# A change to a kernel

A Trainium2 kernel in Tile for eight cores. Each change is traced through the code before it is run; then its result is given, and at the end why.

## The inputs

From the reference program:

~~~python
D_MODEL = 1024
BATCH = 1
SEQ = 512
DEPTH = 2
N_A = DEPTH // 2
N_B = DEPTH - N_A
PLE_DIM = 256
SSM_WIDTH = D_MODEL
SSM_GROUP = 16
SSM_GROUPS = SSM_WIDTH // SSM_GROUP
SSM_STATE = 64
SSM_CHUNK = 128
DT_MIN = 0.001
DT_MAX = 0.1
HEAD_DIM = 64
V_DIM = 2 * HEAD_DIM
N_HEADS = D_MODEL // V_DIM
ATTN_WIDTH = N_HEADS * V_DIM
Q_BLOCK = 128
REL_BUCKETS = 32
REL_MAX_EXACT = REL_BUCKETS // 2
REL_MAX_DIST = 128
EPS = 1e-6
NEG_INF = -1e30
kernel_name = "yoco_s5_diffattn_hybrid"
_drawn_inputs = setup_float32
def setup_float32(seed: int = 0) -> dict:
    key = jax.random.key(0)
    ks = iter(jax.random.split(key, 40))
    def nrm(shape, std):
        return jax.random.normal(next(ks), shape, jnp.float32) * std
    def gain(shape):
        return 1.0 + nrm(shape, 0.02)
    E, G, P, C = SSM_WIDTH, SSM_GROUPS, SSM_STATE, SSM_GROUP
    inp = {}
    inp['x'] = nrm((BATCH, SEQ, D_MODEL), 1.0)
    inp['p'] = nrm((DEPTH, BATCH, SEQ, PLE_DIM), 1.0)
    inp['a_norm_g'] = gain((N_A, D_MODEL))
    inp['a_w_in'] = nrm((N_A, D_MODEL, 2 * E), D_MODEL ** -0.5)
    inp['a_lam_re'] = -0.5 + nrm((N_A, G, P), 0.01)
    inp['a_lam_im'] = jnp.float32(math.pi) * jnp.arange(P, dtype=jnp.float32) + nrm((N_A, G, P), 0.01)
    inp['a_log_dt'] = jax.random.uniform(next(ks), (N_A, G), jnp.float32, math.log(DT_MIN), math.log(DT_MAX))
    inp['a_b_re'] = nrm((N_A, G, P, C), (2 * C) ** -0.5)
    inp['a_b_im'] = nrm((N_A, G, P, C), (2 * C) ** -0.5)
    inp['a_c_re'] = nrm((N_A, G, C, P), 0.5)
    inp['a_c_im'] = nrm((N_A, G, C, P), 0.5)
    inp['a_d'] = nrm((N_A, E), 1.0)
    inp['a_w_glu'] = nrm((N_A, E, 2 * E), E ** -0.5)
    inp['a_w_out'] = nrm((N_A, E, D_MODEL), E ** -0.5)
    inp['kv_norm_g'] = gain((D_MODEL,))
    inp['w_k'] = nrm((D_MODEL, N_HEADS * 2 * HEAD_DIM), D_MODEL ** -0.5)
    inp['w_v'] = nrm((D_MODEL, N_HEADS * V_DIM), D_MODEL ** -0.5)
    inp['k_norm_g'] = gain((HEAD_DIM,))
    inp['b_norm_g'] = gain((N_B, D_MODEL))
    inp['b_w_in'] = nrm((N_B, D_MODEL, N_HEADS * 2 * HEAD_DIM + ATTN_WIDTH), D_MODEL ** -0.5)
    inp['b_q_norm_g'] = gain((N_B, HEAD_DIM))
    inp['b_lam_q1'] = nrm((N_B, HEAD_DIM), 0.1)
    inp['b_lam_k1'] = nrm((N_B, HEAD_DIM), 0.1)
    inp['b_lam_q2'] = nrm((N_B, HEAD_DIM), 0.1)
    inp['b_lam_k2'] = nrm((N_B, HEAD_DIM), 0.1)
    inp['b_subln_g'] = gain((N_B, V_DIM))
    inp['b_w_out'] = nrm((N_B, ATTN_WIDTH, D_MODEL), ATTN_WIDTH ** -0.5)
    inp['rel_bias'] = nrm((REL_BUCKETS, N_HEADS), 0.5)
    inp['ple_w_proj'] = nrm((DEPTH, PLE_DIM, D_MODEL), 0.5 * PLE_DIM ** -0.5)
    inp['ple_w_gate'] = nrm((DEPTH, D_MODEL, D_MODEL), D_MODEL ** -0.5)
    return inp
def setup_float32(seed=0):
    import zlib
    import numpy as np
    out = dict(_drawn_inputs(seed))
    spreads = {}
    factors = {'a_norm_g': 7.872,
     'a_lam_re': 8.0,
     'kv_norm_g': 5.733,
     'k_norm_g': 8.0,
     'b_norm_g': 5.893,
     'b_q_norm_g': 8.0,
     'b_lam_q1': 5.462,
     'b_lam_k1': 8.0,
     'b_subln_g': 8.0}
    for name, (base, spread) in spreads.items():
        noise = np.random.default_rng([zlib.crc32(name.encode()), seed]).standard_normal(out[name].shape)
        drawn = base * np.exp(spread * noise) if base else spread * noise
        out[name] = __import__('jax').numpy.asarray(drawn.astype(out[name].dtype))
    for name, factor in factors.items():
        out[name] = (out[name] * factor).astype(out[name].dtype)
    return out
def setup_inputs():
    return {k: jnp.asarray(v).astype(jnp.bfloat16) for k, v in setup_float32(0).items()}
~~~

## The kernel

This version passes the check below. Parts that the changes do not touch are left out, as marked.

~~~python
import math
import ml_dtypes
import numpy as np
import concourse.bass as bass
import concourse.tile as tile
from concourse import mybir
from concourse.replica_groups import PhysicalAddress, get_dma_mask_from_physical, logical_to_physical_core_id
F32 = mybir.dt.float32
F16 = mybir.dt.float16
BF = mybir.dt.bfloat16
A = mybir.AluOpType
AF = mybir.ActivationFunctionType
AX = mybir.AxisListType
GROUPS = [list(range(8))]
EPS = 1e-6
LAM_INIT = 0.8 - 0.6 * math.exp(-0.3)
TWO_PI = 6.283185
def input_shard_spec():
    s = ("core_a", "core_b", "hbm")
    return {
        "x": (None, s, None),
        "p": (None, None, s, None),
# ... lines 23 to 34 left out
def _bucket(rel):
    n = max(rel, 0)
    if n < 16:
        return n
    nf = np.float32(n)
    v = np.log(nf / np.float32(16)) / np.float32(math.log(128 / 16)) * np.float32(16)
    return min(16 + int(np.float32(v)), 31)
def _consts():
# ... lines 43 to 46 left out
    for x in range(640):
        rel = 511 - x
        if rel >= 0:
            oh[_bucket(rel), x] = 1
        else:
            oh[32, x] = 1
    sel = np.zeros((2, 8, 4, 128), np.float32)
# ... lines 54 to 57 left out
def kernel(tc, ins, outs):
    nc = tc.nc
    out = outs[0]
    V, S, G, PE, SP = nc.vector, nc.scalar, nc.gpsimd, nc.tensor, nc.sync
# ... lines 62 to 67 left out
    with ExitStack() as es:
        sb = es.enter_context(tc.sbuf_pool(name="sb", bufs=1))
        rot = es.enter_context(tc.sbuf_pool(name="rot", bufs=2))
        ps = es.enter_context(tc.psum_pool(name="ps", bufs=4))
        psS = es.enter_context(tc.psum_pool(name="psS", bufs=1))
        dr = es.enter_context(tc.tile_pool(name="dr", bufs=1, space=bass.MemoryType.DRAM))
        es.enter_context(nc.allow_non_contiguous_dma(reason="small parameter layouts"))
        es.enter_context(nc.allow_low_precision(reason="fp16 activations"))
        def bank(name, shape=None, dt=F32):
            return ps.tile(shape or [128, 512], dt, name=name, tag="b")
        ET = mybir.EngineType
# ... lines 79 to 82 left out
        AG = dict(repeat="R p f -> S p R f")
        A2A = dict(rearrange="R p S f -> S p R f")
        def open_(dsts, stream):
            cm = tc.collective(replica_groups=GROUPS, shared_outs=dsts, sems=len(dsts), stream=stream)
            return cm, cm.__enter__(), dsts
        def push(opened, first, srcs, **kw):
            cm, cc, dsts = opened
            these = list(zip(dsts[first:], srcs, cc.sems[first:]))
            incs = [cc.remote_dma_broadcast_einops(d, s_, remote_sem=rs, **kw) for d, s_, rs in these]
            for (d, _, rs), inc in zip(these, incs):
                cc.wait_inc(rs, inc, acquire=[d])
        def send_(opened, srcs, between=None, **kw):
            cm, cc, dsts = opened
            incs = []
            for d, s_, rs in zip(dsts, srcs, cc.sems):
                if incs and between:
                    between()
                incs.append(cc.remote_dma_broadcast_einops(d, s_, remote_sem=rs, **kw))
            for d, rs, inc in zip(dsts, cc.sems, incs):
                cc.wait_inc(rs, inc, acquire=[d])
            cm.__exit__(None, None, None)
        xt0 = sb.tile([128, 2, 8, 4, 64], F16, name="xt0")
        yallt = sb.tile([128, 2, 8, 256], F16, name="yallt")
        yall = [yallt[:, h] for h in range(2)]
        y2a = sb.tile([128, 8, 64], F16, name="y2a")
        xallt = sb.tile([128, 4, 8, 2, 64], F16, name="xallt")
        xall = [xallt[:, i] for i in range(4)]
        stall = sb.tile([128, 8, 2, 64], F16, name="stall")
        o2a = sb.tile([128, 8, 64], F16, name="o2a")
        V1 = sb.tile([16, 128], BF, name="V1")
        ldt = sb.tile([4, 2], BF, name="ldt")
        cst = sb.tile([128, 73], F32, name="cst")
        bt = sb.tile([128, 2, 4, 16], BF, name="bt")
        ct_n = sb.tile([128, 2, 64], BF, name="ct_n")
        xo = sb.tile([64, 1024], BF, name="xo")
        idb = sb.tile([128, 128], BF, name="idb")
        SP.dma_start(out=xo[:], in_=ins["x"][0])
        S.dma_start(out=idb[:], in_=id_d[:, :])
        SP.dma_start(out=V1[0:4, :], in_=ins["a_lam_re"][0].rearrange("(q g) p -> q (g p)", g=2))
        SP.dma_start(out=V1[4:8, :], in_=ins["a_lam_im"][0].rearrange("(q g) p -> q (g p)", g=2))
        S.dma_start(out=V1[8:16, :], in_=ins["a_norm_g"][0].rearrange("(k p) -> k p", p=128))
        G.dma_start(out=ldt[:], in_=ins["a_log_dt"][0, :].rearrange("(q g) -> q g", g=2))
        G.dma_start(out=cst[:], in_=cst_d[:, :])
        c0 = open_([xt0[:, h].rearrange("p r k t -> p r (k t)") for h in range(2)], "c0")
        pid = SP.partition_id()
        wuz = sb.tile([128, 8, 2, 128], BF, name="wuz", tag="wa")
# ... lines 129 to 135 left out
        wproj = sb.tile([128, 2, 2, 1024], BF, name="wproj")
        V2 = sb.tile([20, 128], BF, name="V2")
        rb = sb.tile([33, 1], BF, name="rb")
        lv = sb.tile([1, 4, 64], BF, name="lv")
# ... lines 140 to 148 left out
        dum = sb.tile([128, 1], F32, name="dum")
        V.memset(dum[:], 1.0)
        dum2 = sb.tile([128, 1], F32, name="dum2")
        def preload(f):
            S.activation(dum2[:], dum[:], f)
        preload(AF.Exp)
        W = sb.tile([128, 2, 9, 2, 16, 4], F16, name="W")
        KB = sb.tile([128, 8, 128], F16, name="KB")
        XW = sb.tile([128, 2, 8, 4, 2, 16], F16, name="XW")
        id16 = sb.tile([128, 128], F16, name="id16")
        ones = sb.tile([128, 128], BF, name="ones")
        bones = sb.tile([128, 128], BF, name="bones")
        k64 = sb.tile([1, 128], BF, name="k64")
# ... lines 162 to 164 left out
        wm = sb.tile([128, 512], BF, name="wm")
        V.memset(wm[:], 0.0)
        V.memset(ones[:], 1.0)
        V.memset(k64[:], 64.0)
        mgc = sb.tile([128, 2], F32, name="mgc")
# ... lines 170 to 173 left out
        S4 = [psS.tile([128, 512], F32, name=f"S4{i}", tag=f"S4{i}") for i in range(4)]
        wbank = [S4[0][:]]
        def warm(n):
            for _ in range(n):
                PE.matmul(wbank[0], lhsT=ones[:], rhs=wm[:], start=True, stop=True)
        ncst = cst[:, 0:9]
        mcst = cst[:, 9:73]
        ssx = sb.tile([64, 1], F32, name="ssx")
        rsx = sb.tile([64, 1], F32, name="rsx")
        junk = rot.tile([128, 1024], BF, name="junk", tag="big")
        xn = sb.tile([64, 1024], F16, name="xn")
        ldw = sb.tile([4, 2, 64], BF, name="ldw")
        V.tensor_copy(ldw[:], ldt[:].unsqueeze(2).to_broadcast([4, 2, 64]))
        V.scalar_tensor_tensor(junk[0:64, :], xo[:], 1.0, xo[:], A.mult, A.mult, accum_out=ssx[:])
        vps = bank("vps", [128, 20], BF)
        warm(3)
        PE.transpose(vps[:, 0:16], V1[:], idb[0:16, 0:16])
        PE.transpose(vps[:, 16:20], ldw[:].rearrange("q g p -> q (g p)"), idb[0:4, 0:4])
        warm(6)
        pv = sb.tile([128, 20], F32, name="pv")
        V.tensor_copy(pv[:], vps[:])
        V.tensor_copy(id16[:], idb[:])
        lr, li, g_a, ld = pv[:, 0:4], pv[:, 4:8], pv[:, 8:16], pv[:, 16:20]
        dt_ = sb.tile([128, 4], F32, name="dt_")
        S.activation(dt_[:], ld, AF.Exp)
        aa = sb.tile([128, 4], F32, name="aa")
        th = sb.tile([128, 4], F32, name="th")
        na = sb.tile([128, 9, 4], F32, name="na")
        mg = sb.tile([128, 9, 4], F32, name="mg")
        MAGIC = 12582912.0
        angS = sb.tile([128, 2, 36], F32, name="angS")
        rndS = sb.tile([128, 2, 36], F32, name="rndS")
# ... lines 206 to 208 left out
        hvx = sb.tile([64, 1], F32, name="hvx")
        ntx = sb.tile([64, 1], F32, name="ntx")
# ... lines 211 to 220 left out
        V.scalar_tensor_tensor(rsx[:], ntx[:], 1.5, rsx[:], A.add, A.mult)
        V.tensor_tensor(angS[:], angS[:], rndS[:], A.subtract)
        V.scalar_tensor_tensor(ntx[:], rsx[:], rsx[:], hvx[:], A.mult, A.mult)
        S.activation(mg[:], na[:], AF.Exp)
        preload(AF.Sin)
        scS = sb.tile([128, 2, 36], F32, name="scS")
        S.activation(scS[:], angS[:], AF.Sin, scale=TWO_PI)
        t8 = sb.tile([128, 4], F32, name="t8")
        t8r = sb.tile([128, 4], F32, name="t8r")
        G.tensor_scalar(t8[:], th[:], 8.0, None, A.mult)
        G.tensor_scalar(t8r[:], t8[:], MAGIC, -MAGIC, A.add, A.add)
        G.tensor_tensor(t8[:], t8[:], t8r[:], A.subtract)
        ang = sb.tile([128, 2, 256], F32, name="ang")
        rnd = sb.tile([128, 2, 256], F32, name="rnd")
# ... lines 235 to 241 left out
        fm = sb.tile([128, 8, 4], F32, name="fm")
# ... lines 243 to 249 left out
        pw = sb.tile([128, 2, 36], F32, name="pw")
# ... lines 251 to 255 left out
        pws = sb.tile([128, 3, 9, 4], F16, name="pws")
        xh0 = [sb.tile([128, 4, 64], F16, name=f"xh0{h}") for h in range(2)]
        xtp = [bank(f"xtp{h}", [128, 4, 64], F16) for h in range(2)]
        for k in range(8):
            PE.transpose(xtp[k // 4][:, k % 4], xn[:, k * 128 : (k + 1) * 128], id16[0:64, 0:64])
        warm(3)
        V.tensor_tensor(
            xh0[0][:], xtp[0][:], g_a[:, 0:4].unsqueeze(2).to_broadcast([128, 4, 64]), A.mult
        )
        for k in range(4):
            S.mul(xh0[1][:, k], xtp[1][:, k], g_a[:, 4 + k : 5 + k])
        S.mul(pws[:, 0], Ar, 1.0 / 64)
        S.mul(pws[:, 1], Ai, -1.0 / 64)
        S.mul(pws[:, 2], Ar, -1.0 / 64)
        V.tensor_scalar(nr, Ar[:, 1], -1.0, None, A.add)
        V.tensor_tensor(f2, Ai[:, 1], li, A.mult)
# ... lines 272 to 274 left out
        V.tensor_tensor(f1, f1, f2, A.add)
        V.tensor_tensor(f3, f3, f4, A.subtract)
        V.scalar_tensor_tensor(fr, f1, 64.0, den, A.mult, A.mult)
        V.scalar_tensor_tensor(fi, f3, 64.0, den, A.mult, A.mult)
        R = sb.tile([128, 4, 2, 64], F32, name="R")
        def rot_setup():
            G.tensor_copy(
                R[:].rearrange("p q r k -> p q (r k)"),
                mg[:, 8].unsqueeze(2).to_broadcast([128, 4, 128]),
            )
            G.memset(R[:, :, :, 0:1], 0.0)
            G.tensor_tensor(ang[:, 0], ang[:, 0], rnd[:, 0], A.subtract)
        send_(c0, [xh0[h][:].rearrange("p k t -> p (k t)") for h in range(2)], between=rot_setup, **AG)
        c1 = open_(yall, "c1")
        wg = sb.tile([128, 8, 2, 128], BF, name="wg")
        pt = sb.tile([64, 2, 256], BF, name="pt")
        wout = sb.tile([128, 8, 1024], BF, name="wout", tag="wo")
        wgate = sb.tile([128, 8, 1024], BF, name="wgate", tag="wgt")
        wkv = sb.tile([128, 8, 2, 128], BF, name="wkv")
        wqz = sb.tile([128, 8, 2, 128], BF, name="wqz")
        oh = sb.tile([33, 640], BF, name="oh")
        sel = sb.tile([16, 512], BF, name="sel")
# ... lines 297 to 309 left out
        sc = sb.tile([128, 3, 4, 64], F16, name="sc")
        scf = sc[:].rearrange("p s q k -> p s (q k)")
        ctp = bank("ctp", [128, 2, 128], BF)
        for r in range(2):
            PE.transpose(ctp[0:64, r], ct_n[:, r], idb[:])
            PE.transpose(ctp[64:128, r], ct_n[:, r], idb[:])
        CP = sb.tile([128, 2, 16, 4], BF, name="CP")
        for g2 in range(2):
# ... lines 318 to 326 left out
        gg = sb.tile([128, 7, 8, 4], F32, name="gg")
# ... lines 328 to 331 left out
        V.tensor_tensor(gg[:, 6], Ai[:, 0:8], b8(fr), A.mult)
        V.tensor_tensor(gg[:, 0], gg[:, 3], gg[:, 4], A.subtract)
        V.tensor_tensor(gg[:, 1], gg[:, 5], gg[:, 6], A.add)
        V.tensor_scalar(gg[:, 2], gg[:, 1], -1.0, None, A.mult)
        TX = sb.tile([128, 4, 8, 4, 16], F16, name="TX")
        def cprod(eng, dst, coef, mat, n):
            eng.tensor_tensor(
                dst,
                coef.unsqueeze(3).to_broadcast([128, n, 4, 16]),
                mat.unsqueeze(1).to_broadcast([128, n, 4, 16]),
                A.mult,
            )
        def cadd(eng, dst, T, r):
            for g2 in range(2):
                pr = slice(64 * g2, 64 * g2 + 64)
                eng.tensor_tensor(
                    dst[pr, r, :, :, g2].rearrange("p n q c -> p (n q) c"),
                    T[pr, 2 * r].rearrange("p n q c -> p (n q) c"),
                    T[pr, 2 * r + 1].rearrange("p n q c -> p (n q) c"),
                    A.add,
                )
        XS = sb.tile([128, 2, 8, 128], F16, name="XS")
        def xs_transpose(xp, r, n0, n1):
            for n in range(n0, n1):
                PE.transpose(xp[:, n - n0], XW[:, r, n].rearrange("p q g c -> p (q g c)"), id16[:])
        def wprod(eng, dst, coef, mat):
            eng.tensor_tensor(
                dst,
                coef.unsqueeze(2).to_broadcast([128, 9, 16, 4]),
                mat.unsqueeze(1).to_broadcast([128, 9, 16, 4]),
                A.mult,
            )
        def wadd(eng, r):
            for g2 in range(2):
                pr = slice(64 * g2, 64 * g2 + 64)
                eng.tensor_tensor(
                    W[pr, r, :, g2].rearrange("p n c q -> p n (c q)"),
                    TW[pr, 2 * r].rearrange("p n c q -> p n (c q)"),
                    TW[pr, 2 * r + 1].rearrange("p n c q -> p n (c q)"),
                    A.add,
                )
        TW = sb.tile([128, 4, 9, 16, 4], F16, name="TW", tag="wb")
# ... lines 374 to 382 left out
        wprod(V, TW[:, 2], pws[:, 2], CP[:, 1])
        warm(4)
        pu = bank("pu")
        def pu_half(h):
            for k in range(4 * h, 4 * h + 4):
                PE.matmul(pu[:], lhsT=wuz[:, k, 0], rhs=xt0[:, k // 4, :, k % 4], start=k == 0, stop=k == 7)
        u = sb.tile([128, 8, 64], F16, name="u")
        pu_half(0)
        xp0 = bank("xp0", [128, 8, 128], F16)
        xs_transpose(xp0, 0, 0, 8)
        S.copy(XS[:, 0], xp0[:])
        pu_half(1)
        V.tensor_copy(u[:], pu[:].rearrange("p (k j) -> p j k", j=8))
        xp1 = [bank(f"xp1{h}", [128, 4, 128], F16) for h in range(2)]
        for h in range(2):
            xs_transpose(xp1[h], 1, 4 * h, 4 * h + 4)
# ... lines 399 to 402 left out
        for r in range(2):
            for j in range(8):
                for q in range(4):
                    rows = slice(32 * q, 32 * q + 32)
                    PE.matmul(
                        S4[q][:, r * 64 : r * 64 + 64],
                        lhsT=XS[rows, r, 7 - j],
                        rhs=u[rows, j],
# ... lines 411 to 413 left out
        Sv = sb.tile([128, 4, 2, 64], F16, name="Sv")
        for q in range(4):
            S.copy(Sv[:, q].rearrange("p r k -> p (r k)"), S4[q][:, 0:128])
        preload(AF.Gelu_apprx_tanh)
        P1 = sb.tile([128, 4, 2, 64], F16, name="P1")
        P2 = sb.tile([128, 4, 2, 64], F16, name="P2")
        gt = sb.tile([128, 4, 2, 64], F16, name="gt")
        H = sb.tile([128, 4, 2, 64], F16, name="H")
        Q1 = sb.tile([128, 4, 2, 64], F16, name="Q1")
        Q2 = sb.tile([128, 4, 2, 64], F16, name="Q2")
        def hv(t_, h):
            return t_[:, 2 * h : 2 * h + 2]
        def fl(t_, h):
            return hv(t_, h).rearrange("p q r k -> p (q r k)")
        def rotate(d1, d2, src, h):
            sch = sc[:, :, 2 * h : 2 * h + 2]
            V.tensor_tensor(hv(d2, h)[:, :, 0], hv(src, h)[:, :, 1], sch[:, 0], A.mult)
            V.tensor_tensor(hv(d2, h)[:, :, 1], hv(src, h)[:, :, 0], sch[:, 2], A.mult)
            V.tensor_tensor(
                hv(d1, h), hv(src, h), sch[:, 1].unsqueeze(2).to_broadcast([128, 2, 2, 64]), A.mult
            )
# ... lines 435 to 440 left out
        rotate(Q1, Q2, gt, 0)
        V.tensor_tensor(hv(H, 0), hv(Q1, 0), hv(Q2, 0), A.subtract)
        rotate(Q1, Q2, gt, 1)
        V.tensor_tensor(hv(H, 1), hv(Q1, 1), hv(Q2, 1), A.subtract)
        vp2 = bank("vp2", [128, 20], BF)
        PE.transpose(vp2[:], V2[:], idb[0:20, 0:20])
        pv2 = sb.tile([128, 20], F32, name="pv2")
        S.copy(pv2[:], vp2[:])
        g_kv, g_b = pv2[:, 0:8], pv2[:, 8:16]
        g_sub, g_q, g_k, dcol = (pv2[:, 16 + i : 17 + i] for i in range(4))
        pz = bank("pz")
        def pz_part(k0, k1):
            for k in range(k0, k1):
                PE.matmul(pz[:], lhsT=wuz[:, k, 1], rhs=xt0[:, k // 4, :, k % 4], start=k == 0, stop=k == 7)
        pz_part(0, 5)
        kp = bank("kp", [128, 8, 32])
        for q in range(4):
            for r in range(2):
# ... lines 459 to 469 left out
        did = sb.tile([128, 128], F16, name="did")
        G.tensor_scalar(did[:], id16[:], dcol, None, A.mult)
        G.tensor_tensor(KB[:, 0], KB[:, 0], did[:], A.add)
        tz = sb.tile([128, 512], F32, name="tz", tag="f2a")
        S.activation(tz[:], pz[:], AF.Tanh, scale=0.5)
        yp = bank("yp", [128, 8, 64])
        for tau in range(8):
            PE.matmul(
                yp[:, tau:8], lhsT=KB[:, tau], rhs=u[:, 0 : 8 - tau], start=tau == 0, stop=False,
                skip_group_check=True,
            )
        for q2 in range(2):
            for r in range(2):
                for j in range(8):
                    for q in (2 * q2, 2 * q2 + 1):
                        PE.matmul(
                            yp[32 * q : 32 * q + 32, j, 1:64],
                            lhsT=W[:, r, j + 1, :, :, q].rearrange("p g c -> p (g c)"),
                            rhs=H[:, q, r, 0:63],
                            start=False,
                            stop=(q2 == 1 and r == 1 and j == 7),
                            skip_group_check=True,
                        )
        y = [sb.tile([128, 256], F16, name=f"y{h}") for h in range(2)]
# ... lines 494 to 499 left out
        zz = sb.tile([128, 512], F32, name="zz", tag="f2b")
        V.scalar_tensor_tensor(zz[:], tz[:], 1.0, pz[:], A.add, A.mult)
        def transpose_own(dst, src, n, ident, dt, scale=1.0):
            tp = bank("tpo", [128, n, 64], dt)
            for k in range(n):
                PE.transpose(tp[:, k], src[:, k * 128 : (k + 1) * 128], ident[0:64, 0:64])
            S.mul(dst, tp[:], scale)
        xoT = sb.tile([128, 8, 64], BF, name="xoT")
        transpose_own(xoT[:], xo[:], 8, idb, BF)
        pTt = []
        for l in range(2):
            pT = sb.tile([128, 2, 64], BF, name=f"pT{l}")
            transpose_own(pT[:], pt[:, l], 2, idb, BF, scale=1.0 - 0.5 * l)
            pTt.append(pT)
        pp = sb.tile([128, 8, 64], F16, name="pp")
        ppt = [sb.tile([128, 512], F16, name=f"ppt{l}") for l in range(2)]
        def ple_proj(l):
            pps = bank("pps", [128, 8, 64])
            for c in range(8):
                for k in range(2):
                    PE.matmul(
                        pps[:, c],
                        lhsT=wproj[:, l, k, c * 128 : (c + 1) * 128],
                        rhs=pTt[l][:, k],
                        start=k == 0,
                        stop=k == 1,
                    )
            S.mul(pp[:], pps[:], 0.5)
        def ple_tok(l, o_):
            for k in range(2):
                for a in range(2):
                    PE.matmul(
                        o_[64 * a : 64 * a + 64, :], lhsT=pTt[l][:, k],
                        rhs=wproj[:, l, k, 512 * a : 512 * a + 512], start=k == 0, stop=k == 1,
                    )
            S.mul(ppt[l][:], o_, 0.5 + 0.5 * l)
        warm(3)
        line = sb.tile([128, 640], BF, name="line")
        for h in range(2):
            lp = bank("lp", [128, 320])
            PE.matmul(
                lp[:], lhsT=rb[:].to_broadcast([33, 128]), rhs=oh[:, 320 * h : 320 * h + 320],
                start=True, stop=True,
            )
            S.copy(line[:, 320 * h : 320 * h + 320], lp[:])
# ... lines 545 to 547 left out
        scr = dr.tile([128 * 640], BF, name="scr")
        TB = sb.tile([128, 512], BF, name="TB")
        skew = scr[127 : 127 + 128 * 639].rearrange("(p f) -> p f", f=639)[:, 0:512]
        lp2 = sb.tile([1, 2, 64], F32, name="lp2")
        V.tensor_tensor(lp2[:], lv[:, 0::2], lv[:, 1::2], A.mult)
        lse = sb.tile([1, 2], F32, name="lse")
        V.reduce_sum(lse[:], lp2[:], axis=AX.X)
        gsub = sb.tile([128, 1], F32, name="gsub")
        V.tensor_scalar(gsub[:], g_sub, 0.5 * (1.0 - LAM_INIT), None, A.mult)
        gq8 = sb.tile([128, 1], F32, name="gq8")
        V.tensor_scalar(gq8[:], g_q, 0.125, None, A.mult)
        y2 = sb.tile([128, 8, 64], F16, name="y2")
        y2f = y2[:].rearrange("p s f -> p (s f)")
        for h in range(2):
            pgb = bank("pgb", [128, 256])
            pga = bank("pga", [128, 256])
            for k in range(8):
                PE.matmul(pgb[:], lhsT=wg[:, k, 1], rhs=yall[h][:, k], start=k == 0, stop=k == 7)
            for k in range(8):
                PE.matmul(pga[:], lhsT=wg[:, k, 0], rhs=yall[h][:, k], start=k == 0, stop=k == 7)
            tb = rot.tile([128, 256], F32, name="tb")
# ... lines 569 to 572 left out
        ple_proj(0)
        ple_tok(0, bank("ppk")[:])
        warm(2)
        send_(c2, [y2[:]], **A2A)
        c3 = open_(
# ... lines 578 to 583 left out
        SP.dma_start(out=scr[:].rearrange("(p f) -> p f", f=640), in_=line[:])
        SP.dma_start(out=wkv[:, :, 0, :], in_=ins["w_k"].rearrange("(k p) n -> p k n", p=128))
        bwin = ins["b_w_in"][0].rearrange("(k p) n -> p k n", p=128)
        SP.dma_start(out=wqz[:, :, 0], in_=bwin[:, :, bass.ds(pid * 128, 128)])
        wkvf = sb.tile([128, 8, 2, 128], F16, name="wkvf")
        wqzf = sb.tile([128, 8, 2, 128], F16, name="wqzf", tag="wb")
        def square64(sq, xs, h):
            S.activation(sq[:, 4 * h : 4 * h + 4], xs, AF.Square)
        def sumsq64(sp_, sq, h):
            for c in range(4 * h, 4 * h + 4):
                PE.matmul(sp_[:], lhsT=ones[:], rhs=sq[:, c], start=c == 0, stop=c == 7)
        def meansq64(sp_, name):
            ms = sb.tile([128, 64], F32, name=name + "ms")
            V.tensor_scalar(ms[:], sp_[:], 1.0 / 1024, EPS, A.mult, A.add)
            return ms
        def mm64(o_, w, act, c0, c1):
            for c in range(c0, c1):
                for k in range(8):
                    PE.matmul(
                        o_[:, c - c0],
                        lhsT=w[:, k, c * 128 : (c + 1) * 128],
                        rhs=act[:, k],
                        start=False,
                        stop=k == 7,
                        skip_group_check=True,
                    )
        def layer_tail(res, wo, act, wgt, name, middle):
            x1 = sb.tile([128, 8, 64], F16, name=name + "x1", tag="tx1")
            sq = sb.tile([128, 8, 64], BF, name=name + "sq1", tag="tsq")
            nss = bank(name + "ss", [128, 1])
            for h in range(2):
                cs = slice(4 * h, 4 * h + 4)
                po = bank(name + "po", [128, 4, 64])
                res(po, h)
                mm64(po, wo, act, 4 * h, 4 * h + 4)
                square64(sq, po[:], h)
                V.tensor_copy(x1[:, cs], po[:])
            def sums(h):
                for c in range(4 * h, 4 * h + 4):
                    for a in range(2):
                        PE.matmul(
                            nss[64 * a : 64 * a + 64], lhsT=sq[:, c], rhs=ones[:, 0:1], start=c == 0, stop=c == 7
                        )
            sums(0)
            pg = [bank(name + f"pg{i}", [128, 256]) for i in range(2)]
            def gate(k0, k1, i):
                for k in range(k0, k1):
                    for a in range(2):
                        PE.matmul(
                            pg[i][64 * a : 64 * a + 64], lhsT=x1[:, k],
                            rhs=wgt[:, k, 512 * a + 256 * i : 512 * a + 256 * i + 256],
                            start=k == 0, stop=k == 7,
                        )
# ... lines 637 to 642 left out
            ms, hv_, rs, nt_ = (sb.tile([128, 1], F32, name=name + nm) for nm in ("ms", "hv", "rs", "nt"))
# ... lines 644 to 649 left out
            ths = [rot.tile([128, 256], F16, name=name + "th", tag="tth") for _ in range(2)]
# ... lines 651 to 653 left out
        def gated(l, th, i):
            V.tensor_tensor(th[:], th[:], ppt[l][:, 256 * i : 256 * i + 256], A.mult)
        x2a = sb.tile([128, 2, 2, 2, 64], F16, name="x2a")
        x2t = [x2a[:, i].rearrange("p c a t -> p (c a) t") for i in range(2)]
        kt = lambda k: 4 * (k % 2) + k // 2
        xp = sb.tile([128, 8, 64], F16, name="xp", tag="txp")
        def res_a(po, h):
            PE.matmul(
                po[:].rearrange("p c t -> p (c t)"), lhsT=idb[:],
                rhs=xoT[:, 4 * h : 4 * h + 4].rearrange("p c t -> p (c t)"), start=True, stop=False, skip_group_check=True,
            )
        def res_b(po, h):
            for i in range(2):
                PE.matmul(
                    po[:, 2 * i : 2 * i + 2], lhsT=id16[:], rhs=x2a[:, i, :, h], start=i == 0, stop=False,
                    skip_group_check=True,
                )
        ths = layer_tail(
            res_a, wout, y2a, wgate, "A",
            lambda x1: G.tensor_tensor(xp[:], x1[:], pp[:], A.add),
        )
        warm(1)
        for i in range(2):
            gated(0, ths[i], i)
        for i in range(2):
            tx = bank("tx", [128, 2, 2, 64])
            for c in range(2):
                PE.matmul(
                    tx[:, c].rearrange("p a t -> p (a t)"), lhsT=ths[i][:, 128 * c : 128 * c + 128], rhs=id16[:],
                    start=c == 0, stop=c == 1, skip_group_check=True,
                )
            for c in range(2):
                V.tensor_tensor(x2a[:, i, c], tx[:, c], xp[:, 2 * i + c :: 4], A.add)
        push(c3, 0, [x2a[:, i // 2, i % 2].rearrange("p a t -> p (a t)") for i in range(4)], **AG)
        def fold(eng, dst, src, g, i, h):
            kv = lambda t: t.rearrange("p (a h c) i n -> p h a c i n", a=2, h=2)[:, h, :, :, i]
            eng.tensor_tensor(
                kv(dst[:]), kv(src[:]),
                g.rearrange("p (a h c) -> p h a c", a=2, h=2)[:, h].unsqueeze(3).to_broadcast([128, 2, 2, 128]),
                A.mult,
            )
        sq2 = sb.tile([128, 8, 64], BF, name="sq2", tag="tsq")
        n2ss = bank("n2ss", [128, 64])
        for h in range(2):
            square64(sq2, x2t[h], h)
            sumsq64(n2ss, sq2, h)
        preload(AF.Sqrt)
        fold(V, wkvf, wkv, g_kv, 0, 0)
        fold(V, wqzf, wqz, g_b, 0, 0)
        ms2 = meansq64(n2ss, "n2")
        iv2 = sb.tile([128, 64], F32, name="iv2")
        st = sb.tile([128, 2, 64], F16, name="st")
        V.reciprocal(iv2[:], ms2[:])
        V.tensor_scalar(st[:, 1].bitcast(BF), ms2[:], EPS, None, A.mult)
        S.activation(st[:, 0], iv2[:], AF.Sqrt)
        S.copy(wkv[0:1, 0, 1, 0:1], st[0:1, 0, 0:1])
        SP.dma_start(out=wkv[:, :, 1, :], in_=ins["w_v"].rearrange("(k p) n -> p k n", p=128))
        SP.dma_start(out=TB[:], in_=skew)
        SP.dma_start(out=wqz[:, :, 1], in_=bwin[:, :, bass.ds(pid * 128 + 1024, 128)])
        push(c3, 4, [st[:].rearrange("p s t -> p (s t)")], **AG)
        c3[0].__exit__(None, None, None)
        c4 = open_([o2a[:]], "c4")
        r2all = stall[:, :, 0]
        e2row = stall[0:1, :, 1].bitcast(BF)
        fold(V, wkvf, wkv, g_kv, 0, 1)
        fold(V, wqzf, wqz, g_b, 0, 1)
        e2c = sb.tile([1, 512], BF, name="e2c")
        V.tensor_copy(e2c[:].rearrange("o (r t) -> o r t", r=8), e2row)
        order = [kt(k) for k in range(8)]
        def fold_k(dst, src, g, ks):
            for k in ks:
                G.tensor_scalar(dst[:, k, 1], src[:, k, 1], g[:, k : k + 1], None, A.mult)
        fold_k(wkvf, wkv, g_kv, order[0:5])
        wout2 = sb.tile([128, 8, 1024], BF, name="wout2", tag="wo")
        wgate2 = sb.tile([128, 8, 1024], BF, name="wgate2", tag="wgt")
        SP.dma_start(out=wout2[:], in_=ins["b_w_out"][0].rearrange("(k p) n -> p k n", p=128))
        SP.dma_start(out=wproj[:, 1], in_=ins["ple_w_proj"][1].rearrange("(k p) n -> p k n", p=128))
        SP.dma_start(out=wgate2[:], in_=ins["ple_w_gate"][1].rearrange("(k p) n -> p k n", p=128))
        o2 = sb.tile([128, 8, 64], F16, name="o2")
        o2f = o2[:].rearrange("p s f -> p (s f)")
        stt, scr_ps = {}, {}
        lo, hi, al = slice(0, 256), slice(256, 512), slice(0, 512)
        pk, pq = bank("pk"), bank("pq")
        sqs = [sb.tile([128, 512], BF, name=nm + "sq") for nm in "kq"]
        raw = [sb.tile([128, 512], F32, name=nm + "raw", tag=t) for nm, t in (("k", "f2a"), ("q", "f2b"))]
        for h in range(4):
            for i, (o_, w) in enumerate(((pk, wkvf), (pq, wqzf))):
                for k in range(2):
                    PE.matmul(
                        o_[:], lhsT=w[:, kt(2 * h + k), 0], rhs=xall[h][:, :, k],
                        start=h + k == 0, stop=h == 3 and k == 1,
                    )
                if h == 3:
                    S.activation(sqs[i][:], o_[:], AF.Square)
        def proj(o_, w, k0, k1):
            for k in range(k0, k1):
                PE.matmul(o_[:], lhsT=w[:, kt(k), 1], rhs=xall[k // 2][:, :, k % 2], start=k == 0, stop=k == 7)
        kqss = bank("kqss", [128, 16])
        for t in range(4):
            PE.matmul(
                kqss[:, 4 * t : 4 * t + 4], lhsT=e2c[:, 128 * t : 128 * t + 128], rhs=k64[:, 0:4], start=t == 0,
                stop=False, skip_group_check=True,
            )
        def kq_sums(i):
            for t in range(4):
                PE.matmul(
                    kqss[:, 4 * t + 2 * i : 4 * t + 2 * i + 2], lhsT=sqs[i][:, 128 * t : 128 * t + 128],
                    rhs=bones[:, 0:128:64], start=False, stop=True, skip_group_check=True,
                )
        ivn = [sb.tile([128, 8], F32, name=f"ivn{i}") for i in range(2)]
        rn = [sb.tile([128, 8], F32, name=f"rn{i}") for i in range(2)]
        rhl = [sb.tile([128, 2, 8], BF, name=f"rhl{i}") for i in range(2)]
        rTs = [sb.tile([16, 128], BF, name=f"rTs{i}") for i in range(2)]
        kT = sb.tile([128, 512], F16, name="kT")
        qT = sb.tile([128, 512], F16, name="qT")
        rT = bank("rT", [16, 2, 128], BF)
        pvt = bank("pvt")
        vT = sb.tile([128, 8, 64], F16, name="vT")
        def rnorm_inv(i):
            V.reciprocal(
                ivn[i][:].rearrange("p (t c) -> p t c", t=4),
                kqss[:].rearrange("p (t i c) -> p t i c", t=4, i=2)[:, :, i],
            )
            S.activation(rhl[i][:, 0], ivn[i][:], AF.Sqrt, scale=64.0)
            S.activation(rn[i][:], ivn[i][:], AF.Sqrt, scale=64.0)
        def rspread(i):
            V.tensor_tensor(rhl[i][:, 1], rn[i][:], rhl[i][:, 0], A.subtract)
            PE.transpose(rT[:, i], rhl[i][:].rearrange("p h n -> p (h n)"), idb[:])
            V.tensor_copy(rTs[i][:], rT[:, i])
        def rrows(i):
            for t in range(4):
                PE.matmul(
                    S4[2 + i][:, 128 * t : 128 * t + 128],
                    lhsT=sel[:, 128 * t : 128 * t + 128], rhs=rTs[i][:], start=True, stop=True,
                )
        def score_bias(St, b):
            for c in range(2):
                PE.matmul(
                    St[c], lhsT=idb[:], rhs=TB[:, 384 - 128 * b : 512], start=True, stop=False, skip_group_check=True
                )
        St3 = [S4[c][:] for c in range(2)]
        St2 = [S4[2 + c][:, 0:384] for c in range(2)]
        V.tensor_scalar(raw[0][:], pk[:], g_k, None, A.mult)
        kq_sums(0)
        rnorm_inv(0)
        warm(1)
        kq_sums(1)
        rnorm_inv(1)
        S.mul(raw[1][:], pq[:], gq8[:])
        S.activation(lse[:], lse[:], AF.Exp)
        rspread(0)
        proj(pvt, wkvf, 0, 1)
        rspread(1)
        rrows(0)
        proj(pvt, wkvf, 1, 2)
        rrows(1)
        proj(pvt, wkvf, 2, 3)
        score_bias(St3, 3)
        V.tensor_tensor(kT[:], raw[0][:], S4[2][:], A.mult)
        for hs in (hi, lo):
            V.tensor_tensor(qT[:, hs], raw[1][:, hs], S4[3][:, hs], A.mult)
        nl1 = sb.tile([1, 1], F32, name="nl1")
        nl2 = sb.tile([1, 2], BF, name="nl2")
        nlam = sb.tile([128, 1], F32, name="nlam")
        G.tensor_tensor(nl1[:], lse[:, 1:2], lse[:, 0:1], A.subtract)
        G.tensor_scalar(nl1[:], nl1[:], -LAM_INIT, None, A.add)
        G.tensor_copy(nl2[:, 0:1], nl1[:])
        G.tensor_tensor(nl2[:, 1:2], nl1[:], nl2[:, 0:1], A.subtract)
        fold_k(wkvf, wkv, g_kv, order[5:8])
        for k in order[0:5]:
            S.mul(wqzf[:, k, 1], wqz[:, k, 1], g_b[:, k : k + 1])
        fold_k(wqzf, wqz, g_b, order[5:8])
        def scores(St, b):
            n = 128 * (b + 1)
            qs = slice(128 * b, 128 * b + 128)
            for c in range(2):
                d_ = slice(64 * c, 64 * c + 64)
                PE.matmul(St[c], lhsT=qT[d_, qs], rhs=kT[d_, 0:n], start=False, stop=True, skip_group_check=True)
            scr_ps[b] = St
        scores(St3, 3)
        proj(pvt, wkvf, 3, 4)
        score_bias(St2, 2)
        scores(St2, 2)
        proj(pvt, wkvf, 4, 6)
        pvb = bank("pvb")
        pv_ = pvb[:].bitcast(F16)[:, 0:512].rearrange("p (t d) -> p t d", t=4)
        vv = sb.tile([128, 4, 128], F16, name="vv")
        z_ = sb.tile([128, 8, 64], F32, name="z_")
        zf = z_[:].rearrange("p r t -> p (r t)")
        e_ = sb.tile([128, 512], F32, name="e_", tag="f2c")
        zz2 = sb.tile([128, 512], F32, name="zz2")
        SM = sb.tile([128, 4, 2], F32, name="SM")
        RR = sb.tile([128, 4, 2], F32, name="RR")
        rat = sb.tile([128, 4], F32, name="rat")
        SSO = sb.tile([128, 6, 4], F32, name="SSO")
        def exps(b):
            n = 128 * (b + 1)
            nm, St = stt[b], scr_ps[b]
            E = sb.tile([128, 2, n], F16, name=f"E{b}")
            for c in range(2):
                S.activation(
                    E[:, c], St[c], AF.Exp, bias=nm[:, c : c + 1], accum_out=SM[:, b, c : c + 1]
                )
            stt[b] = E
        dg = [sb.tile([128, 128], BF, name=f"dg{b}") for b in range(4)]
        tps = {}
        def first_term(b):
            E = stt[b]
            tps[b] = S4[0 if b % 2 else 2][:].rearrange("p (k q) -> p k q", k=4)
            for kb in range(b + 1):
                PE.matmul(
                    tps[b][:, kb], lhsT=E[:, 0, 128 * kb : 128 * kb + 128], rhs=id16[:], start=kb == 0, stop=False,
                    skip_group_check=True,
                )
        def second_term(b):
            E = stt[b]
            V.tensor_tensor(rat[:, b : b + 1], SM[:, b, 0:1], nlam[:], A.mult)
            V.reciprocal(RR[:, b, 1:2], SM[:, b, 1:2])
            V.tensor_scalar(dg[b][:], idb[:], RR[:, b, 1:2], rat[:, b : b + 1], A.mult, A.mult)
            for kb in range(b + 1):
                PE.matmul(
                    tps[b][:, kb], lhsT=E[:, 1, 128 * kb : 128 * kb + 128], rhs=dg[b][:], start=False, stop=True,
                    skip_group_check=True,
                )
        def pt_copy(b, copy):
            stt[b] = rot.tile([128, 4, 128], BF, name="PT")
            copy(stt[b][:, 0 : b + 1], tps[b][:, 0 : b + 1])
        def pv_mm(b):
            for kb in range(b + 1):
                PE.matmul(op[b], lhsT=stt[b][:, kb], rhs=vv[:, kb], start=kb == 0, stop=kb == b)
        def squares(b):
            sq = rot.tile([128, 128], BF, name="osq")
            S.activation(sq[:], op[b], AF.Square, accum_out=SSO[:, 0, b : b + 1])
        s1 = [bank("s10"), bank("s11")]
        pz2 = bank("pz2")
        St1 = [s1[c][:, 0:256] for c in range(2)]
        St0 = [s1[c][:, 256:384] for c in range(2)]
        op = {3: S4[1][:, 0:128], 2: S4[3][:, 0:128], 1: pvb[:, 256:384], 0: s1[1][:, 384:512]}
        for b, St in ((1, St1), (0, St0)):
            score_bias(St, b)
            scores(St, b)
        proj(pvt, wkvf, 6, 8)
        nlp = pvb[:, 384:385]
        for i in range(2):
            PE.matmul(nlp, lhsT=ones[0:1, :], rhs=nl2[:, i : i + 1], start=i == 0, stop=i == 1)
        def max_part(b, c):
            if c == 0:
                stt[b] = sb.tile([128, 2], F32, name=f"nm{b}")
            V.tensor_reduce(stt[b][:, c : c + 1], scr_ps[b][c], axis=AX.X, op=A.max, negate=True)
        max_part(3, 0)
        max_part(3, 1)
        exps(3)
        max_part(2, 0)
        max_part(2, 1)
        exps(2)
        max_part(1, 0)
        max_part(1, 1)
        exps(1)
        proj(pz2, wqzf, 0, 5)
        V.tensor_copy(nlam[:], nlp[:])
        first_term(3)
        second_term(3)
        max_part(0, 0)
        max_part(0, 1)
        exps(0)
        first_term(2)
        second_term(2)
        V.tensor_tensor(vT[:], pvt[:].rearrange("p (r t) -> p r t", r=8), r2all, A.mult)
        proj(pz2, wqzf, 5, 8)
        for t in range(4):
            PE.transpose(pv_[:, t], vT[:, 2 * t : 2 * t + 2].rearrange("p r t -> p (r t)"), id16[:])
        pt_copy(3, V.tensor_copy)
        S.copy(vv[:], pv_)
        first_term(1)
        second_term(1)
        pt_copy(2, S.copy)
        first_term(0)
        second_term(0)
        V.tensor_tensor(z_[:], pz2[:].rearrange("p (r t) -> p r t", r=8), r2all, A.mult)
        S.activation(e_[:], zf, AF.Tanh, scale=0.5)
        G.tensor_scalar(e_[:], e_[:], 1.0, gsub[:], A.add, A.mult)
        G.tensor_tensor(zz2[:], e_[:], zf, A.mult)
        pv_mm(3)
        pv_mm(2)
        squares(3)
        squares(2)
        pt_copy(1, V.tensor_copy)
        pt_copy(0, V.tensor_copy)
        pv_mm(1)
        pv_mm(0)
        squares(1)
        squares(0)
        ss_, el, l0, r_, hs_, ns_ = (SSO[:, i] for i in range(6))
        V.tensor_copy(l0, SM[:, :, 0])
        V.scalar_tensor_tensor(el, l0, EPS, l0, A.mult, A.mult)
        warm(4)
        V.scalar_tensor_tensor(l0, ss_, 1.0 / 128, el, A.mult, A.add)
        V.tensor_scalar(r_.bitcast(I32), l0.bitcast(I32), -0.5, 1597463007.0, A.mult, A.add)
        V.tensor_scalar(hs_, l0, -0.5, None, A.mult)
        for _ in range(2):
            V.tensor_tensor(ns_, r_, r_, A.mult)
            V.tensor_tensor(ns_, ns_, hs_, A.mult)
            V.scalar_tensor_tensor(r_, ns_, 1.5, r_, A.add, A.mult)
        on = sb.tile([128, 4, 128], F16, name="on")
        for b in (0, 1, 2, 3):
            if b % 2:
                S.mul(on[:, b], op[b], r_[:, b : b + 1])
            else:
                V.tensor_scalar(on[:, b], op[b], r_[:, b : b + 1], None, A.mult)
        oT = [bank(f"oT{h}", [128, 2, 128], F16) for h in range(2)]
        for b in range(4):
            PE.transpose(oT[b // 2][:, b % 2], on[:, b], id16[:])
        for h in range(2):
            qs = slice(256 * h, 256 * h + 256)
            V.tensor_tensor(o2f[:, qs], oT[h][:].rearrange("p b q -> p (b q)"), zz2[:, qs], A.mult)
        send_(c4, [o2[:]], **A2A)
        tpf = S4[2][:]
        ple_tok(1, tpf)
        warm(3)
        fallt = sb.tile([128, 2, 8, 256], BF, name="fallt", tag="wa2")
        fall = [fallt[:, i] for i in range(2)]
        gather = [tc.collective(replica_groups=GROUPS, shared_outs=fall, sems=2, stream="c5")]
        gather.append(gather[0].__enter__())
        xpt = sb.tile([128, 512], F16, name="xpt")
        def flip(x1):
            for c in range(4):
                for a in range(2):
                    PE.matmul(
                        tpf[64 * a : 64 * a + 64, 128 * c : 128 * c + 128], lhsT=x1[:, 4 * a + c], rhs=id16[:],
                        start=False, stop=True, skip_group_check=True,
                    )
            S.copy(xpt[:], tpf)
        ths = layer_tail(res_b, wout2, o2a, wgate2, "B", flip)
        for i in range(2):
            gated(1, ths[i], i)
            V.tensor_tensor(fall[i][:, 0], ths[i][:], xpt[:, 256 * i : 256 * i + 256], A.add)
        c5 = gather[1]
        for arm in tc.SwitchCoreId([ET.Pool], n=128):
            rank = arm.logical % 8
            first = arm.logical - rank
            chip = [logical_to_physical_core_id(first + r) for r in range(8)]
            to = PhysicalAddress.from_phys(chip[0])
            masks = [get_dma_mask_from_physical(c, chip[0]) for c in chip]
            if rank == 0:
                c5.wait_entry_barrier(synchronizes=fall)
                for f, sem in zip(fall, c5.sems):
                    c5.wait_inc(sem, sum(m.bit_count() for m in masks[1:]), acquire=[f[:]])
            else:
                for f, sem in zip(fall, c5.sems):
                    c5.remote_dma(
                        f[:, rank], f[:, 0], remote_sem=sem,
                        pid=to.pnc, routing_id=to.rid, dma_engine_mask=masks[rank],
                    )
        gather[0].__exit__(None, None, None)
        outr = out[0].rearrange("(r p) d -> p r d", p=64)
        with tc.If(pid == 0):
# ... lines 1010 to 1015 left out
~~~

## The check

Each version is built for the chip and then run in the instruction-level simulator with its race detector on. The run must end, and the outputs must be finite and agree with the reference within bounds. A version can fail by a data race, a semaphore race, a deadlock, NaN or inf, wrong values, a read of memory that it has not written, or a refusal by the build. The simulator fills memory that was never written with NaN and refuses most reads of bytes that still belong to an earlier tile. Tile gives a tile its slot at its first write; tiles of one tag take their slots in the order in which the code first writes them, while other ready work may be reordered; a deadlock over slots is found when the kernel is built.

## Change 1, to the kernel above

~~~diff
--- before.py
+++ after.py
@@ -793,36 +793,32 @@
                 )
         St3 = [S4[c][:] for c in range(2)]
         St2 = [S4[2 + c][:, 0:384] for c in range(2)]
-        V.tensor_scalar(raw[0][:], pk[:], g_k, None, A.mult)
         kq_sums(0)
         rnorm_inv(0)
-        warm(1)
+        V.tensor_scalar(raw[0][:, lo], pk[:, lo], g_k, None, A.mult)
+        warm(3)
+        S.mul(raw[0][:, hi], pk[:, hi], g_k)
         kq_sums(1)
         rnorm_inv(1)
         S.mul(raw[1][:], pq[:], gq8[:])
         S.activation(lse[:], lse[:], AF.Exp)
+        score_bias(St3, 3)
         rspread(0)
         proj(pvt, wkvf, 0, 1)
         rspread(1)
         rrows(0)
-        proj(pvt, wkvf, 1, 2)
         rrows(1)
-        proj(pvt, wkvf, 2, 3)
-        score_bias(St3, 3)
         V.tensor_tensor(kT[:], raw[0][:], S4[2][:], A.mult)
         for hs in (hi, lo):
             V.tensor_tensor(qT[:, hs], raw[1][:, hs], S4[3][:, hs], A.mult)
+        fold_k(wkvf, wkv, g_kv, order[5:8])
+        for k in order[0:4]:
+            S.mul(wqzf[:, k, 1], wqz[:, k, 1], g_b[:, k : k + 1])
+        fold_k(wqzf, wqz, g_b, order[4:8])
         nl1 = sb.tile([1, 1], F32, name="nl1")
-        nl2 = sb.tile([1, 2], BF, name="nl2")
+        onesf = sb.tile([1, 128], F32, name="onesf")
+        G.memset(onesf[:], 1.0)
         nlam = sb.tile([128, 1], F32, name="nlam")
-        G.tensor_tensor(nl1[:], lse[:, 1:2], lse[:, 0:1], A.subtract)
-        G.tensor_scalar(nl1[:], nl1[:], -LAM_INIT, None, A.add)
-        G.tensor_copy(nl2[:, 0:1], nl1[:])
-        G.tensor_tensor(nl2[:, 1:2], nl1[:], nl2[:, 0:1], A.subtract)
-        fold_k(wkvf, wkv, g_kv, order[5:8])
-        for k in order[0:5]:
-            S.mul(wqzf[:, k, 1], wqz[:, k, 1], g_b[:, k : k + 1])
-        fold_k(wqzf, wqz, g_b, order[5:8])
         def scores(St, b):
             n = 128 * (b + 1)
             qs = slice(128 * b, 128 * b + 128)
@@ -831,10 +827,8 @@
                 PE.matmul(St[c], lhsT=qT[d_, qs], rhs=kT[d_, 0:n], start=False, stop=True, skip_group_check=True)
             scr_ps[b] = St
         scores(St3, 3)
-        proj(pvt, wkvf, 3, 4)
         score_bias(St2, 2)
         scores(St2, 2)
-        proj(pvt, wkvf, 4, 6)
         pvb = bank("pvb")
         pv_ = pvb[:].bitcast(F16)[:, 0:512].rearrange("p (t d) -> p t d", t=4)
         vv = sb.tile([128, 4, 128], F16, name="vv")
@@ -892,15 +886,16 @@
         for b, St in ((1, St1), (0, St0)):
             score_bias(St, b)
             scores(St, b)
-        proj(pvt, wkvf, 6, 8)
+        proj(pvt, wkvf, 1, 8)
+        proj(pz2, wqzf, 0, 4)
         nlp = pvb[:, 384:385]
-        for i in range(2):
-            PE.matmul(nlp, lhsT=ones[0:1, :], rhs=nl2[:, i : i + 1], start=i == 0, stop=i == 1)
         def max_part(b, c):
             if c == 0:
                 stt[b] = sb.tile([128, 2], F32, name=f"nm{b}")
             V.tensor_reduce(stt[b][:, c : c + 1], scr_ps[b][c], axis=AX.X, op=A.max, negate=True)
         max_part(3, 0)
+        V.scalar_tensor_tensor(nl1[:], lse[:, 1:2], -LAM_INIT, lse[:, 0:1], A.add, A.subtract)
+        PE.matmul(nlp, lhsT=onesf[:], rhs=nl1[:], start=True, stop=True)
         max_part(3, 1)
         exps(3)
         max_part(2, 0)
@@ -909,7 +904,6 @@
         max_part(1, 0)
         max_part(1, 1)
         exps(1)
-        proj(pz2, wqzf, 0, 5)
         V.tensor_copy(nlam[:], nlp[:])
         first_term(3)
         second_term(3)
@@ -919,7 +913,7 @@
         first_term(2)
         second_term(2)
         V.tensor_tensor(vT[:], pvt[:].rearrange("p (r t) -> p r t", r=8), r2all, A.mult)
-        proj(pz2, wqzf, 5, 8)
+        proj(pz2, wqzf, 4, 8)
         for t in range(4):
             PE.transpose(pv_[:, t], vT[:, 2 * t : 2 * t + 2].rearrange("p r t -> p (r t)"), id16[:])
         pt_copy(3, V.tensor_copy)
~~~

### Trace

1. The hunks, in order.
 - raw[0] is now filled in two halves: V writes columns 0:256 and S writes 256:512, both from PSUM tile `pk`. `warm(1)` becomes `warm(3)`.
 - `score_bias(St3, 3)` moves ahead of `rspread(0)` and touches S4[0] and S4[1].
 - `proj(pvt, ...)` pieces 1..5 leave this region.
 - The folds move up. The wqzf split becomes S `order[0:4]` and G `order[4:8]`.
 - `nl2` disappears, `onesf` [1,128] F32 appears, and G's four nl1 operations go.
 - `proj(pvt, wkvf, 1, 8)` and `proj(pz2, wqzf, 0, 4)` now stand after the block-0 scores.
 - nl1 comes from one V operation, and nlp from one F32 matmul after `max_part(3, 0)`.
 - `proj(pz2, wqzf, 5, 8)` becomes `4, 8`, and the old `0, 5` call goes.

2. Split raw[0]. `V.tensor_scalar(raw[0][:, lo], pk[:, lo], g_k, ...)` and `S.mul(raw[0][:, hi], pk[:, hi], g_k)` cover 0:256 and 256:512, so all 512 columns that kT reads are written. `lo` and `hi` are defined above `pk`. g_k is a [128,1] F32 column of pv2, the operand form used in `S.mul(raw[1][:], pq[:], gq8[:])`.
 Do V and S collide in pk's bank? The Trainium skill's PSUM page says that two engines in one bank and quadrant collide even at disjoint columns and even when both read. Tile serializes same-bank accesses of two engines within one tensor, and both accesses go through the one tile `pk`. The S Square of pk is held apart in the same way. The collision does not arise.

3. `warm(3)` writes all of `wbank[0]`, printed as S4[0]; a reassignment could sit in omitted lines. Can it erase the bias? In the code it precedes `score_bias(St3, 3)`, which writes S4[0] with start=True; both are PE writes to one tile, and the write-after-write edge orders them. No `warm` stands between that bias and the scores. `warm(4)` comes after the squares, in the unchanged part.

4. The early bias stays open in S4[0] and S4[1] while other matmuls run. Does another start=True hit those banks before `scores(St3, 3)`? In between are `PE.transpose(rT...)` in the rT bank, `proj(pvt, wkvf, 0, 1)` in the pvt bank, and `rrows(0)`, `rrows(1)` in S4[2] and S4[3]. None lands in S4[0] or S4[1], so the bits that the bias set survive and the scores add. TB is loaded by `SP.dma_start(out=TB[:], in_=skew)` well before this point.

5. Loop coverage. For pvt, `proj(.., 0, 1)` gives k=0 with start, and `proj(.., 1, 8)` gives k=1..7 with stop at 7. For pz2, 0..3 starts and 4..7 stops. Each group has its own bank, so interleaved starts elsewhere do not clear its bits.
 Folds: k=0 reads wkvf[:, order[0], 1], k=4 reads order[4], both from the earlier G fold 0:5; k=5..7 read G's 5:8. For wqzf, k=0..3 are S and k=4..7 are G. All eight slices are written under those names before their reads.

6. New nl1: `V.scalar_tensor_tensor(nl1[:], lse[:, 1:2], -LAM_INIT, lse[:, 0:1], A.add, A.subtract)` is (lse1 − LAM_INIT) − lse0. The old value was (lse1 − lse0) − LAM_INIT, equal up to fp32 rounding. The Exp that writes lse is on S, above, and Tile adds that wait. Both SBUF inputs start at partition 0, so the Vector quadrant hazard does not apply.

7. New matmul: `PE.matmul(nlp, lhsT=onesf[:], rhs=nl1[:], start=True, stop=True)`. lhsT is [1,128] and rhs [1,1], both F32; the output is [128,1] F32 in PSUM. Is F32 legal? The language reference says that matmul itself loads fp32 weights, so the type is accepted. onesf is written by `G.memset(onesf[:], 1.0)`; nl1 by step 6. The old pair split nl1 into a BF high part and remainder; one F32 product by 1.0 carries at least that. No reader of nl2 remains in the printed code.

8. PSUM slots, tag "b", four buffers. The first-write order used to be pk, pq, kqss, rT, pvt, s10, s11, pvb, pz2. Now `proj(pz2, wqzf, 0, 4)` precedes the nlp matmul, so it is pk, pq, kqss, rT, pvt, s10, s11, pz2, pvb.
 - pvt can follow pk, released after both raw[0] halves.
 - s10 can follow pq, after raw[1].
 - s11 can follow kqss, after `rnorm_inv(1)`.
 - pz2 can follow rT, after the second rTs copy.
 - pvb is then the fifth live tile beside pvt, s10, s11 and pz2, and has to wait.

9. Which release can pvb get, and does it depend on pvb? s10's last readers are `max_part(0, 0)` and `exps(0)` through St0. They need the block-0 scores, nm0, E0 and SM, none of which is nlam or pvb. pvt's last reader is the vT multiply, needing the pvt sums and r2all, also free of pvb. s11 does hang on pvb, since op[0] lies in it and needs vv. pz2's reader z_ needs only pz2 and r2all. Three of the four holders can thus be freed without pvb.

10. Strict code order on V would be worse. `V.tensor_copy(nlam[:], nlp[:])` precedes `max_part(0, 0)` and the vT multiply; nlp waits for a slot and the slot waits for those, a cycle. Does the schedule keep that order? Same-tag first writes keep code order, while other ready work may be reordered. The nlam copy is not ready while nlp lacks its slot, whereas `max_part(0, 0)`, `max_part(0, 1)` and `exps(0)` are ready once block 0's scores are in. The scheduler may put them ahead, s10 is freed, and pvb takes it. The oT tiles come after pvb and wait on nothing that waits on them. No true dependency cycle exists.

11. Inside pvb the uses keep their order: nlp at column 384, pv_ in bytes 0..1023 (F32 columns 0..255), op[1] at 256:384. The nlp matmul completes its group before the transposes, and clearing bits leaves its data for the nlam copy. The columns are disjoint, and the shared tile serializes engines on the bank.

12. Space: onesf adds 512 bytes of row and nl2's few bytes go; growth is small and the total cannot be formed here. No explicit wait or semaphore is removed; c4's sends are untouched.

13. Weighing: values, coverage and open accumulation groups agree. The riskiest change is pvb's first write becoming the fifth claim on four banks; it is closed by `exps(0)` and the vT line, neither of which reads nlam. What risk remains is that slot order at build, then the F32 matmul. The forecast is a pass.

Verdict before the run: it passes the check (chance of passing: 81 in 100).

### Result

The version deadlocked.

~~~text
concourse.bass_interp.DeadlockException: Deadlock detected!
Tile pvb_1045 (needed by I-1083, InstMatmult from kernel.py::898) is waiting for a slot of tag 'b' of pool 'ps' (bufs=4); all of that tag's slots are held by pvt_981, pz2_1060, s10_1058, s11_1059.
If the tiles on a line above must be live at the same time, raise bufs= for their tag or give some of them another tag.
Core 0, ins I-1100, InstTensorCopy from kernel.py::907 deadlocked waiting for instruction I-1083, InstMatmult from kernel.py::898 to complete in instruction I-1100
Core 0, ins I-1101, InstMatmult from kernel.py::858 deadlocked waiting for instruction I-1083, InstMatmult from kernel.py::898 to start in instruction I-1101
Core 0, ins I-1102, InstMatmult from kernel.py::858 deadlocked waiting for instruction I-1101, InstMatmult from kernel.py::858 to start in instruction I-1102
Core 0, ins I-1103, InstMatmult from kernel.py::858 deadlocked waiting for instruction I-1102, InstMatmult from kernel.py::858 to start in instruction I-1103
Core 0, ins I-1105, InstTensorTensor from kernel.py::864 deadlocked waiting for instruction I-1100, InstTensorCopy from kernel.py::907 to complete in instruction I-1105
Core 0, ins I-1106, InstReciprocal from kernel.py::865 deadlocked waiting for instruction I-1105, InstTensorTen
~~~

## Trying a fix

The message says that `pvb`, needed by the nlp matmul (I-1083, line 898), has no slot beside `pvt`, `pz2`, `s10` and `s11`. `V.tensor_copy(nlam[:], nlp[:])` (I-1100) waits for it, and second_term's `rat` multiply (I-1105) waits for I-1100; the text is cut there. The readers that would free `s10` and `pvt`, `max_part(0, ...)` with `exps(0)` and the vT multiply, follow on V, so step 10's rejected cycle is real. The moved `proj(pz2, wqzf, 0, 4)` set it off by taking the slot left by `rT` before `pvb`. A repair has to restore `pvb` before `pz2`. Placing the pz2 piece just behind the nlp matmul does so, still ahead of its old place, and leaves the bank layout alone.

~~~diff
--- before.py
+++ after.py
@@ -888,5 +888,4 @@
             scores(St, b)
         proj(pvt, wkvf, 1, 8)
-        proj(pz2, wqzf, 0, 4)
         nlp = pvb[:, 384:385]
         def max_part(b, c):
@@ -897,4 +896,5 @@
         V.scalar_tensor_tensor(nl1[:], lse[:, 1:2], -LAM_INIT, lse[:, 0:1], A.add, A.subtract)
         PE.matmul(nlp, lhsT=onesf[:], rhs=nl1[:], start=True, stop=True)
+        proj(pz2, wqzf, 0, 4)
         max_part(3, 1)
         exps(3)
~~~

`pvb` now takes the slot of `rT`, so nlam and the V part of `second_term(3)` can finish without `pz2`. Then `max_part(0, ...)` and `exps(0)` free `s10` for `pz2`, even in strict code order. TensorE may stand at `pz2` meanwhile, but none of those V and S operations needs a later matmul. No space is added. The remaining risk is a second fault hidden until now, chiefly in the F32 matmul; a pass is likely. Chance of passing: 87 in 100.

The patched version passed the check.

The run confirms that claiming `pvb` before `pz2` ends the deadlock, which cures the fault; the patched version was not run on a chip. The hunks of change 1 were not tested one by one, and no other place for the pz2 piece was tried. It gives up the early pz2 start: `pz2` is fifth again and waits for a freed slot, with `first_term(3)` behind it on TensorE. Restoring `pvb` before `pz2` need not be the only repair, as the try had it: `nlp` could leave `pvb` for a free column elsewhere. The try also put `exps(0)` on V; it runs on the Scalar engine and waits there for `max_part(0, ...)` on V.

## Why change 1 failed

The rule comes from the code and the message: tag `b` of pool `ps` has `bufs=4`, and, with each engine's order fixed as this kernel's `tc.manual_schedule` fixes it, an instruction waiting for a slot holds up the work behind it on its engine. Before the change `pvb` was fourth and `pz2` fifth. While `proj(pz2, wqzf, 0, 5)` waited on TensorE, Vector could still run nlam, the block-3 `rat`, `RR` and `dg`, then `max_part(0, ...)`, after which `exps(0)` on the Scalar engine freed a slot.

On a chip. The build stops while the instructions are being ordered, so no program exists and nothing reaches a chip.

The trace in hindsight. Step 10 went wrong. It found the actual cycle, then dropped it with "The scheduler may put them ahead, s10 is freed, and pvb takes it". That assumed, unchecked, that the build would move `max_part(0, 0)` past the blocked nlam copy. Leave for ready work to be reordered is no guarantee that it rescues a slot.

The message shows order being kept. I-1106, a reciprocal of SM, uses no result of I-1105, yet waits for it.

Step 9 counted three holders as free of pvb by data alone, ignoring the Vector and PE instructions before their last readers. Step 13 rested on both. Step 8's claim order was right.

With each engine held to code order, as this kernel's `tc.manual_schedule` holds it, the printed order was enough: five live tiles, four slots, and the nlam copy written before `max_part(0, 0)` and the vT multiply. The F32 matmul of step 7 stands in the patched version, which passed.

To carry over. When a change moves a tile's first write ahead of another of the same tag, count the live tiles against `bufs`, and follow each holder's last reader, and what that reader needs, through data and, where the order of their engines is fixed, as by `tc.manual_schedule`, through the code order of their engines too. Do not close a cycle found that way on a hoped-for reordering.
